# A change to a kernel

A Trainium2 kernel in raw Bass. Each change is traced through the code before it is run; then its result is given, and at the end why.

## The inputs

From the reference program:

~~~python
D_MODEL = 1024
BATCH = 1
SEQ = 256
DEPTH = 1
D_MIX = D_MODEL
GDN_HEADS = 4
GDN_HEAD_DIM = 128
GDN_WIDTH = GDN_HEADS * GDN_HEAD_DIM
CONV_WIDTH = 5
CHUNK = 64
SWA_HEADS = 8
SWA_HEAD_DIM = 64
SWA_WIDTH = SWA_HEADS * SWA_HEAD_DIM
DILATION_PATTERNS = ((128, 1), (512, 4), (2048, 16))
BAND_BLOCK = 64
REL_BUCKETS = 32
REL_MAX_DISTANCE = 1024
D_FF = 2816
EPS = 1e-6
NEG_BIG = -1e30
SPLITS = (3 * GDN_WIDTH, GDN_WIDTH, 2 * GDN_HEADS, 2 * GDN_HEADS, 3 * SWA_WIDTH)
N_IN = sum(SPLITS)
DEPTH_2 = 2
CTX_LEN = 256
GRID_W = 64
HALF = 0.5
N_ADA = 9
CONV_CH = 384
CONV_K = 31
N_HEADS = 8
Q_LORA = 384
KV_LORA = 256
QK_NOPE = 64
QK_ROPE = 32
V_DIM = 64
ROPE_AXIS = QK_ROPE // 2
ROPE_BASE = 10000.0
ATTN_SCALE = (QK_NOPE + QK_ROPE) ** -0.5
Q_BLOCK = 128
FOURIER_GROUPS = 4
FOURIER_GROUP_CH = 128
FOURIER_WIDTH = FOURIER_GROUPS * FOURIER_GROUP_CH
MIX_WIDTH = 2 * CONV_CH + Q_LORA + KV_LORA + QK_ROPE + FOURIER_WIDTH
N_BRANCH = 3
_drawn_inputs = setup_inputs
def setup_inputs(seed=0):
    out = dict(first_inputs(seed))
    for name, value in second_inputs(seed + 1).items():
        if name != "x":
            out[name + "_2"] = value
    return out
def setup_inputs(seed=0):
    import zlib
    import numpy as np
    out = dict(_drawn_inputs(seed))
    spreads = {}
    factors = {'ffn1_norm': 5.448,
     'mix_norm': 4.137,
     'gdn_norm_w': 6.761,
     'q_norm_w': 8.0,
     'k_norm_w': 8.0,
     'rel_bias': 3.091,
     'ffn2_norm': 7.583,
     'final_norm': 2.769,
     'ctx_2': 4.593,
     'g_ffn1_2': 8.0,
     'g_mix_2': 8.0,
     'b_dw_2': 33.544,
     'ln_g_conv_2': 44.355,
     'ln_b_conv_2': 47.88,
     'b_pw_conv_2': 31.231,
     'g_qnorm_2': 8.0,
     'w_uq_2': 2.726,
     'g_kvnorm_2': 8.0,
     'b_fourier_2': 34.124,
     'b_bgate_2': 23.101,
     'g_ffn2_2': 8.0,
     'g_final_2': 7.767}
    for name, (base, spread) in spreads.items():
        noise = np.random.default_rng([zlib.crc32(name.encode()), seed]).standard_normal(out[name].shape)
        drawn = base * np.exp(spread * noise) if base else spread * noise
        out[name] = jnp.asarray(drawn.astype(out[name].dtype))
    for name, factor in factors.items():
        out[name] = (out[name] * factor).astype(out[name].dtype)
    return out
~~~

## The kernel

This version passes the check below. Parts that the changes do not touch are left out, as marked.

~~~python
import math
from contextlib import ExitStack
import numpy as np
import concourse.bass as bass
from concourse import mybir
F32 = mybir.dt.float32
F32R = mybir.dt.float32r
ALU = mybir.AluOpType
ACT = mybir.ActivationFunctionType
AX = mybir.AxisListType.X
D, T, FF = 1024, 256, 2816
NF = FF // 128
# ... lines 13 to 18 stand in the diff
         ("ln_b", 3), ("b_pw", 8), ("g_q", 3), ("g_kv", 2), ("b_f", 8), ("b_bg", 24)]
def columns():
    at, out = 0, {}
    for name, n in COLS1 + [(f"{name}{l}", n) for l in range(2) for name, n in COLS2] + [("g_final", 8), ("cc", 16)]:
        out[name] = (at, n)
# ... lines 24 to 59 stand in the diff
        for m in range(8):
            yield [(f"wbg{l}", k, 128 * m, 128) for k in range(8)]
            yield [(f"wbg{l}", k, 1024 + 128 * m, 128) for k in range(8)]
            yield [(f"wbg{l}", k, 2048 + 128 * m, 128) for k in range(8)]
            yield [(f"wpw{l}", k, 128 * m, 128) for k in range(3)] + [(f"wo{l}", k, 128 * m, 128) for k in range(4)]
# ... lines 65 to 71 stand in the diff
        unit, n = [], 0
        for p in group:
            if n + p[3] > UC:
                units.append((at, n, unit))
                at, unit, n = at + 128 * n, [], 0
            unit.append((p, n))
            n += p[3]
        units.append((at, n, unit))
# ... lines 80 to 95 left out
def const_blocks2():
    out = {}
    rot = np.zeros((128, 128))
    for a in range(2):
        for i in range(8):
            lo, hi = 64 + 16 * a + i, 64 + 16 * a + 8 + i
# ... lines 102 to 125 left out
    def __init__(self, ap):
        self.ap, self.free, self.held = ap, [], False
    def done(self, *toks):
        self.free, self.held = list(toks), False
class Ring:
    def __init__(self, aps):
        self.slots, self.n = [Slot(a) for a in aps], 0
    def get(self):
        while self.slots[self.n % len(self.slots)].held:
            self.n += 1
            assert not all(s.held for s in self.slots)
        s = self.slots[self.n % len(self.slots)]
        self.n += 1
        s.held = True
        return s
def rounds(gens, width):
    gens, active = iter(gens), []
    while True:
        while len(active) < width:
            g = next(gens, None)
            if g is None:
                break
            active.append(g)
        if not active:
            return
        for g in list(active):
            if next(g, active) is active:
                active.remove(g)
        yield
def run(*gens, width=3):
    for _ in rounds(gens, width):
        pass
def beside(main, *others):
    run(main, *others, width=1 + len(others))
class Prog:
    def __init__(self, nc, stack):
        self.nc, self.stack = nc, stack
        self.q = {e: [] for e in ("pe", "act", "dve", "pool", "sp")}
        self.count = dict.fromkeys(self.q, 0)
        self.seen = {}
        self.sems = {}
        self.table = None
        for e in ("pe", "act", "dve", "pool"):
            self.sem(e)
    def sem(self, name):
        if name not in self.sems:
            self.sems[name] = self.stack.enter_context(self.nc.semaphore("s_" + name))
            self.count[name] = 0
        return name
    def wait(self, e, toks):
        for t in toks:
# ... lines 177 to 182 left out
            if self.seen.get((e, name), 0) < value:
                self.seen[e, name] = value
                self.q[e].append(lambda eng, s=self.sems[name], v=value: eng.wait_ge(s, v))
    def do(self, e, fn, *toks, sig=True):
        self.wait(e, toks)
        if sig:
            self.count[e] += 1
            self.q[e].append(lambda eng, s=self.sems[e]: fn(eng).then_inc(s, 1))
        else:
            self.q[e].append(fn)
        return (e, self.count[e])
    def dma(self, out, in_, name, *toks, e="sp"):
        self.wait(e, toks)
        self.sem(name)
# ... lines 197 to 208 stand in the diff
    def ts(self, e, out, a, s1, s2, op0, op1, *toks):
        if s2 is None:
            return self.do(e, lambda g: g.tensor_scalar(out, a, s1, None, op0), *toks)
        return self.do(e, lambda g: g.tensor_scalar(out, a, s1, s2, op0, op1), *toks)
    def stt(self, out, a, s, b, op0, op1, *toks):
        return self.do("dve", lambda g: g.scalar_tensor_tensor(out=out, in0=a, scalar=s, in1=b, op0=op0, op1=op1), *toks)
# ... lines 215 to 222 left out
    def mm(self, out, w, x, start, stop, *toks, sig=None):
        return self.do("pe", lambda g: g.matmul(out, w, x, start=start, stop=stop), *toks,
                       sig=stop if sig is None else sig)
    def tr(self, out, in_, ident, *toks, sig=True):
        return self.do("pe", lambda g: g.transpose(out, in_, ident), *toks, sig=sig)
    def flush(self):
        nc, q = self.nc, self.q
        with nc.Block() as block:
            @block.sync
            def _(eng):
# ... lines 233 to 235 left out
            def _(eng):
# ... lines 237 to 239 left out
            def _(eng):
# ... lines 241 to 243 left out
            def _(eng):
# ... lines 245 to 247 left out
            def _(eng):
                for f in q["pe"]:
                    f(eng)
class Weights:
    def __init__(self, P, dram):
        self.P, self.dram = P, dram
        self.units, _ = plan()
        e = P.stack.enter_context
        self.raw = e(P.nc.sbuf_tensor("w_raw", [128, NR, UC], F32))
        self.hi = e(P.nc.sbuf_tensor("w_hi", [128, NH, UC], F32R))
        self.lo = e(P.nc.sbuf_tensor("w_lo", [128, NH, UC], F32R))
        self.loaded, self.raw_free, self.landed = 0, {}, {}
        self.nsplit, self.split_tok, self.pe_done = 0, {}, {}
# ... lines 261 to 270 stand in the diff
        self.landed[u] = self.P.dma(self.raw[:, u % NR, 0:n], src, f"w{u % NR}", free)
        self.loaded += 1
    def split(self):
        u = self.nsplit
# ... lines 275 to 289 stand in the diff
        assert p == key, (p, key)
        u, m, last = self.u, p[3], self.i == len(ps) - 1
# ... lines 292 to 304 stand in the diff
        program(P, nc, stack, wstream, cols, consts, consts2, bias, xin, out, taps or {}, stop)
        P.flush()
def program(P, nc, stack, wstream, cols, consts, consts2, bias, xin, out, taps, stop):
    ent = stack.enter_context
    def sb(name, shape, dt=F32, st=None):
        return (st or stack).enter_context(nc.sbuf_tensor(name, shape, dt))
    W = Weights(P, wstream)
    X = sb("X", [128, 8, 512])
    UH, UL = sb("UH", [128, 8, 512], F32R), sb("UL", [128, 8, 512], F32R)
    COL, ncol = columns()
    PC = sb("PC", [128, ncol])
    C1 = sb("C1", [128, 256])
    ident, ones = C1[:, 0:128], C1[:, 128:256]
    tmp = sb("TMP", [128, 7, 512])
    TM = Ring([tmp[:, i, :] for i in range(7)])
    ssb = sb("SSB", [128, 3, 512])
    SSR, RBR = Ring([ssb[:, 0, :]]), Ring([ssb[:, i, :] for i in (1, 2)])
    small = sb("SMALL", [128, 8, 8])
    SM = Ring([small[:, i, :] for i in range(8)])
    MOD = sb("MOD", [128, 2, 72, 2])
    MP = GP = Ring([ent(nc.psum_tensor(f"B{i}", [128, 512], F32))[:] for i in range(8)])
    def col(name, k=0, n=1):
        at, _ = COL[name]
        return PC[:, at + k:at + k + n]
    xload = P.dma(X[:], xin.rearrange("p (c t) -> p c t", c=8), "x")
    cload = P.dma(PC[:], cols, "cols")
    c1load = P.dma(C1[:], consts[:, 0:256], "c1")
    tapped = []
    def tap(name, ap, *toks):
        if name in taps:
            tapped.append(P.dma(taps[name], ap, "tap_" + name, *toks))
        if stop == name:
            P.wait("sp", tapped)
            P.flush()
            P.q = {e: [] for e in P.q}
# ... lines 340 to 346 stand in the diff
            wh, wl, ready, last = W.next(key)
            first, end = i == 0, i == len(keys) - 1
            P.mm(ps, wh, xh(i), first, False, ready, *toks, g.free, each and each[i], sig=False)
            P.mm(ps, wh, xl(i), False, False, sig=False)
            t = P.mm(ps, wl, xh(i), False, end, sig=end or last)
            if last:
                W.release(t)
        return g, ps, t
    def cut(hi, lo, src, *toks):
        a = P.act(hi, src, ACT.Copy, *toks)
        b = P.tt("dve", lo, src, hi.bitcast(F32), ALU.subtract, a)
# ... lines 358 to 378 stand in the diff
    def rsqrt(out_, ps, scale, *toks):
        a = P.act(out_, ps, ACT.Ln, *toks, scale=scale, bias=EPS)
        return P.act(out_, out_, ACT.Exp, a, scale=-0.5), a
    def norm_to_u(r, rtok, gcol, n, *toks):
        ready = []
        for k in range(8):
            t = TM.get()
# ... lines 386 to 388 left out
            ready.append(c)
        r.done(a)
        return ready
    def ada_to_u(r, rtok, A, B, n, *toks):
        ready = []
        for k in range(8):
# ... lines 395 to 401 stand in the diff
            ready.append(d)
        r.done(a)
        return ready
    uh = lambda n, s=0: (lambda k: UH[:, k, s:s + n])
    ul = lambda n, s=0: (lambda k: UL[:, k, s:s + n])
    def ffn(pre, n, ready, gate, tag):
        with ExitStack() as st:
            HH, HL = sb("HH" + tag, [128, NF, n], F32R, st), sb("HL" + tag, [128, NF, n], F32R, st)
# ... lines 410 to 417 stand in the diff
                gg.done(a)
                b = P.tt("dve", h, h, pu, ALU.mult, a, tu)
                gu.done(b)
# ... lines 421 to 426 stand in the diff
                                lambda k: HL[:, k, :], 128, n, each=cuts)
                xt = add_to_x(m, ps, n, gate, t)
                g.done(xt)
                stat.add(X[:, m, 0:n], xt)
            return stat, xt
    def add_to_x(m, ps, n, gate, tok):
        if gate is None:
            return P.stt(X[:, m, 0:n], ps, 0.5, X[:, m, 0:n], ALU.mult, ALU.add, tok)
        for s in range(n // 256):
# ... lines 436 to 441 stand in the diff
    r, rt = stat.rsqrt(D)
# ... lines 443 to 451 stand in the diff
    for m in range(8):
        g, ps, t = gemm([("wout", k, 128 * m, 128) for k in range(8)], uh(256), ul(256), 128, 256, oready)
        a = P.tt("dve", X[:, m, 0:256], X[:, m, 0:256], ps, ALU.add, t)
# ... lines 455 to 472 stand in the diff
        def tile(name, shape, dt=F32):
            return sb(name, shape, dt, st)
        CN = tile("CN", [128, 18 * 128])
        old = every("pe", "act", "dve")
        cn = P.dma(CN[:], consts[:, 256:2560], "cn", old, e="pool")
# ... lines 478 to 480 left out
        CQ = tile("CQ", [128, 12, 256])
        ZG = tile("ZG", [128, 4, 256])
        KT, VT = tile("KT", [128, 2, 512]), tile("VT", [128, 2, 512])
# ... lines 484 to 506 stand in the diff
                c = P.act(CQ[:, j, :], o, ACT.Silu, b, old)
                acc.done(c)
                done[j] = c
            def gates(h):
                g, ps, t = gemm(win(128 * (12 + h)), uh(256), ul(256), 128, 256)
                yield
                zts.append(P.act(ZG[:, h, :], ps, ACT.Silu, t))
# ... lines 514 to 519 stand in the diff
                for k in range(8):
                    wh, wl, rdy, _ = pc[k]
                    x = slice(128 * i, 128 * i + 128)
                    o = g.ap[:, 16 * i:16 * i + 16]
                    P.mm(o, UH[:, k, x], wh, k == 0, False, rdy, g.free, sig=False)
                    P.mm(o, UH[:, k, x], wl, False, False, sig=False)
                    t = P.mm(o, UL[:, k, x], wh, False, k == 7)
# ... lines 527 to 547 left out
        with ExitStack() as s2:
# ... lines 549 to 620 left out
            def band(c):
                o, pts = None, []
                for h in (2 * c, 2 * c + 1):
# ... lines 624 to 664 left out
                    o = o or MP.get()
                    for kc in range(2):
                        t = P.mm(o.ap[b:b + 64, 0:256], VB[:, kc, 64 * h:64 * h + 64], pt.ap[:, kc, :],
                                 kc == 0, kc == 1, ev, vb, o.free)
                    pt.done(t)
# ... lines 670 to 677 stand in the diff
        h4 = lambda ap: ap.rearrange("p (h c) -> p h c", h=4)
        bc = lambda ap: ap.unsqueeze(1).broadcast_to([128, 4, 128])
        cb = lambda ap: ap.unsqueeze(2).broadcast_to([128, 4, 128])
        hs = lambda ap, h: ap[:, 128 * h:128 * h + 128]
        S = [CQ[:, 8 + 2 * d:10 + 2 * d, :].rearrange("p a b -> p (a b)") for d in range(2)]
# ... lines 683 to 688 left out
        def delta(order, d):
# ... lines 690 to 755 left out
            VB_, KD, VN, WT = Y, UL_, T_, UU
            yield
            vbt = P.tt("dve", h4(VB_), h4(VT[:, i, :]), cb(bcol), ALU.mult, kv, ze)
            if order == 1:
# ... lines 760 to 764 left out
                wt = P.act(WT, m.ap, ACT.Copy, e, ul_, scale=-1.0)
# ... lines 766 to 784 left out
            for h in range(4):
                e = P.mm(hs(m.ap, h), hs(VN, h), hs(IT, h), True, order == 0, vn, it, m.free)
                if order == 1:
                    e = P.mm(hs(m.ap, h), hs(S[d], h), hs(gq, h), False, True, q, sd)
            yield
            if i not in first_o:
                first_o[i] = P.copy("dve", OS[:, :, ck], h4(m.ap), e)
# ... lines 792 to 798 stand in the diff
            s, m, r = TM.get(), MP.get(), TM.get()
            sq = P.act(s.ap, v, ACT.Square, s.free, first_o[0], first_o[1])
            mt = P.mm(m.ap, ones, s.ap, True, True, sq, m.free)
            e, f = rsqrt(r.ap, m.ap, 1.0 / 128, mt, r.free)
            m.done(f)
            yield
            x2 = s.ap.rearrange("p (a b) -> p a b", a=2)
            u = P.stt(x2, v, col("gdn_norm_w"), r.ap.rearrange("p (a b) -> p a b", a=2), ALU.mult, ALU.mult, e, mt)
            r.done(u)
            u = P.tt("dve", x2, x2, ZG[:, 2 * c:2 * c + 2, :], ALU.mult, u, zts)
            _, w = cut(UH[:, 2 * c:2 * c + 2, 0:256], UL[:, 2 * c:2 * c + 2, 0:256], x2, u, uq)
# ... lines 810 to 880 stand in the diff
    sq = every("act")
    for k in range(8):
# ... lines 883 to 889 stand in the diff
    with ExitStack() as st:
        def tile(name, shape, dt=F32, s=None):
            return sb(name + L, shape, dt, s or st)
        old = every("pe", "act", "dve", "pool")
        CVH, CVL = tile("CVH", [128, 3, n], F32R), tile("CVL", [128, 3, n], F32R)
        ATH, ATL = tile("ATH", [128, 4, n], F32R), tile("ATL", [128, 4, n], F32R)
        win = lambda c: [(f"win{l}", k, c, 128) for k in range(8)]
        with ExitStack() as s3:
# ... lines 898 to 900 left out
            VC = tile("VC", [128, 3, ns, 286], F32, s3)
# ... lines 902 to 909 left out
            PTR = Ring([PTT[:, 0], PTT[:, 1]])
            pads = [P.do("pool", lambda g: g.memset(VC[:, :, :, 0:15], 0.0), old),
                    P.do("pool", lambda g: g.memset(VC[:, :, :, 271:286], 0.0))]
# ... lines 913 to 924 stand in the diff
                acc.append(P.ts("dve", AC[:, c], VC[:, c, :, 0:256], col(f"w_dw{l}", 31 * c), col(f"b_dw{l}", c),
                                ALU.mult, ALU.add, b, pads))
            def taps_():
                for i in range(1, 31):
# ... lines 929 to 936 stand in the diff
                yield
                e = P.mm(m.ap[:, 0:n], ones, s.ap[:, 0:n], True, True, a, m.free)
                s.done(e)
                yield
                stat = Stat(n)
                for c in range(3):
                    acc[c] = P.stt(fl(AC[:, c]), m.ap[:, 0:n], -1.0 / 384, fl(AC[:, c]), ALU.mult, ALU.add, e)
# ... lines 944 to 947 left out
                r, rt = stat.rsqrt(384, TM)
# ... lines 949 to 955 left out
            def latent(nt, base, gname, hi, lo, nn, got):
                stat, toks = Stat(nn), []
# ... lines 958 to 977 left out
            def attention():
# ... lines 979 to 982 left out
                g, ps, t = gemm([(f"wkr{l}", k, 0, 96) for k in range(8)], uh(512), ul(512), 96, 512)
                a = P.copy("dve", KR[:], ps, t, old)
                g.done(a)
                m, sm = MP.get(), SM.get()
                for i in range(4):
                    e = P.tr(m.ap[:, 128 * i:128 * i + 128], rk.ap[:, 128 * i:128 * i + 128], ident, rkt, m.free)
                rc = P.copy("dve", sm.ap[:, 0:4], m.ap.rearrange("p (i c) -> p i c", i=4)[:, :, 0:1].rearrange(
# ... lines 990 to 995 stand in the diff
                    g = GP.get()
                    x = slice(128 * i, 128 * i + 128)
                    for k in range(2):
                        wh, wl, rdy, _ = pc[k]
                        P.mm(g.ap, CKH[:, k, x], wh, k == 0, False, rdy, ckt, g.free, sig=False)
                        P.mm(g.ap, CKH[:, k, x], wl, False, False, sig=False)
                        t = P.mm(g.ap, CKL[:, k, x], wh, False, k == 1)
# ... lines 1003 to 1009 left out
                def head(h):
# ... lines 1011 to 1077 left out
        FOH, FOL = tile("FOH", [128, 4, n], F32R), tile("FOL", [128, 4, n], F32R)
# ... lines 1079 to 1115 left out
        YH, YL = tile("YH", [128, 8, n], F32R), tile("YL", [128, 8, n], F32R)
        yt = []
        for m in range(8):
# ... lines 1119 to 1140 left out
            _, u = cut(YH[:, m, :], YL[:, m, :], v[0], a0, adone)
# ... lines 1142 to 1144 left out
        stat = Stat(n)
# ... lines 1146 to 1151 left out
        mix2.stat = stat
        tap("y2" + L, X[:], a)
def host_arrays(inputs):
    a = {k: np.asarray(v, dtype=np.asarray(v).dtype) for k, v in inputs.items()}
    wt = {"f1g": a["ffn1_w_gate"][0], "f1u": a["ffn1_w_up"][0], "f1d": a["ffn1_w_down"][0],
          "f2g": a["ffn2_w_gate"][0], "f2u": a["ffn2_w_up"][0], "f2d": a["ffn2_w_down"][0],
          "win": a["w_in"][0], "wout": a["w_out"][0]}
    for l in range(2):
# ... lines 1160 to 1166 stand in the diff
        kv = a["w_ukv_2"][l].reshape(256, 8, 128)
        wt[f"wkn{l}"] = np.concatenate([kv[:, :, :64], np.zeros((256, 8, 32), np.float32)], axis=2).reshape(256, 768)
        wt[f"wv{l}"] = kv[:, :, 64:].reshape(256, 512)
    units, total = plan()
    stream = np.empty(total, np.float32)
    for at, n, ps in units:
        u = stream[at:at + 128 * n].reshape(128, n)
# ... lines 1174 to 1195 left out
    for name, (at, n) in COL.items():
# ... lines 1197 to 1199 left out
    bias = np.ascontiguousarray(strip[idx].transpose(0, 2, 1))
    xt = a["x"][0].T.reshape(8, 128, 256).transpose(1, 0, 2)
# ... lines 1202 to 1217 left out
~~~

## The check

Each version is built for the chip and then run in the instruction-level simulator with its race detector on. The run must end, and the outputs must be finite and agree with the reference within bounds. A version can fail by a data race, a semaphore race, a deadlock, NaN or inf, wrong values, a read of memory that it has not written, or a refusal by the build. The simulator fills memory that was never written with NaN and refuses most reads of bytes that still belong to an earlier tile.

## Change 1, to the kernel above

~~~diff
--- before.py
+++ after.py
@@ -13,6 +13,8 @@
 EPS = 1e-6
 UC = 1024
 NR, NH, AHEAD = 4, 3, 2
+FILL = {"mix1": 5, "swa": 28, "gdn": 13, "f2": 6, "f10": 6, "conv0": 8, "lat0": 2, "head0": 4, "f20": 0, "f11": 6,
+        "conv1": 6, "lat1": 2, "head1": 1, "f21": 6}
 COLS1 = [("ffn1_norm", 8), ("mix_norm", 8), ("ffn2_norm", 8), ("final_norm", 8), ("conv_w", 60),
          ("gdn_norm_w", 1), ("q_norm_w", 1), ("k_norm_w", 1), ("dt_bias", 8), ("a_log", 8)]
 COLS2 = [("b_ada", 72), ("g_ffn1", 8), ("g_mix", 8), ("g_ffn2", 8), ("w_dw", 93), ("b_dw", 3), ("ln_g", 3),
@@ -24,36 +26,48 @@
         at += n
     return out, at
 def pieces():
+    adas = iter([(l, m, k) for l in range(2) for m in range(18) for k in range(0, 8, 2)])
+    def fill(n, name):
+        for l, m, k in [next(adas) for _ in range(n)]:
+            yield [(f"{name}{l}", k, 512 * m, 512), (f"{name}{l}", k + 1, 512 * m, 512)]
     def ffn(p):
-        for j in range(NF):
+        yield [(p + x, k, 0, 128) for k in range(8) for x in "gu"]
+        for j in range(1, NF):
             yield [(p + "g", k, 128 * j, 128) for k in range(8)]
             yield [(p + "u", k, 128 * j, 128) for k in range(8)]
         for m in range(8):
             yield [(p + "d", k, 128 * m, 128) for k in range(NF)]
     yield from ffn("f1")
-    for j in range(12):
+    yield from fill(FILL["mix1"], "adr")
+    yield [("win", k, 128 * j, 128) for k in range(8) for j in range(2)]
+    for j in range(2, 12):
         yield [("win", k, 128 * j, 128) for k in range(8)]
     for j in range(12, 16):
         yield [("win", k, 128 * j, 128) for k in range(8)]
     yield [("win", k, 2048, 16) for k in range(8)]
     for j in range(12):
         yield [("win", k, 2064 + 128 * j, 128) for k in range(8)]
-    for l in range(2):
-        for m in range(18):
-            yield [(f"ada{l}", k, 512 * m, 512) for k in range(8)]
+    yield from fill(FILL["swa"], "ada")
+    yield from fill(FILL["gdn"], "adr")
     for m in range(8):
         yield [("wout", k, 128 * m, 128) for k in range(8)]
+    yield from fill(FILL["f2"], "adr")
     yield from ffn("f2")
     for l in range(2):
+        yield from fill(FILL[f"f1{l}"], "adr")
         yield from ffn(f"f1{l}")
-        for c in range(3):
+        yield from fill(FILL[f"conv{l}"], "adr")
+        yield [(f"win{l}", k, c, 128) for k in range(8) for c in (384, 0)]
+        for c in range(1, 3):
             yield [(f"win{l}", k, 384 + 128 * c, 128) for k in range(8)]
             yield [(f"win{l}", k, 128 * c, 128) for k in range(8)]
         for j in range(5):
+            yield from fill(FILL[f"lat{l}"], "adr")
             yield [(f"win{l}", k, 768 + 128 * j, 128) for k in range(8)]
         yield [(f"wkr{l}", k, 0, 96) for k in range(8)]
         yield [(f"wv{l}", k, 0, 512) for k in range(2)]
         for h in range(8):
+            yield from fill(FILL[f"head{l}"], "adr")
             yield [(f"wuq{l}", k, 96 * h, 96) for k in range(3)] + [(f"wkn{l}", k, 96 * h, 96) for k in range(2)]
         for j in range(4):
             yield [(f"win{l}", k, 1440 + 128 * j, 128) for k in range(8)]
@@ -65,7 +79,9 @@
             yield [(f"wf{l}", k, 128 * m, 128) for k in range(4)]
         for m in range(8):
             yield [(f"wout{l}", k, 128 * m, 128) for k in range(8)]
+        yield from fill(FILL[f"f2{l}"], "adr")
         yield from ffn(f"f2{l}")
+    assert next(adas, None) is None
 def plan():
     units, at = [], 0
     for group in pieces():
@@ -197,12 +213,15 @@
         self.count[name] += 16
         self.q[e].append(lambda eng, s=self.sems[name]: eng.dma_start(out, in_).then_inc(s, 16))
         return (name, self.count[name])
+    def exp_table(self):
+        if self.table != "exp":
+            self.q["act"].append(lambda eng: eng.preload_act_table_set("natural_log_exp_and_others"))
+        self.table = "exp"
     def act(self, out, in_, f, *toks, **kw):
-        if f in (ACT.Exp, ACT.Ln, ACT.Silu, ACT.Sigmoid):
-            table = "natural_log_exp_and_others" if f in (ACT.Exp, ACT.Ln) else f
-            if table != self.table and table != f:
-                self.q["act"].append(lambda eng: eng.preload_act_table_set(table))
-            self.table = table
+        if f in (ACT.Exp, ACT.Ln):
+            self.exp_table()
+        elif f in (ACT.Silu, ACT.Sigmoid):
+            self.table = f
         return self.do("act", lambda g: g.activation(out, in_, f, **kw), *toks)
     def tt(self, e, out, a, b, op, *toks):
         return self.do(e, lambda g: g.tensor_tensor(out, a, b, op), *toks)
@@ -261,10 +280,13 @@
         self.u, self.i = 0, 0
         for _ in range(NR):
             self.load()
+    def kind(self, u):
+        return self.units[u][2][0][0][0][:3] if u < len(self.units) else None
+    def pump(self):
+        while self.loaded < len(self.units) and self.loaded - NR in self.raw_free:
+            self.load()
     def load(self):
         u = self.loaded
-        if u >= len(self.units):
-            return
         at, n, _ = self.units[u]
         src = bass.AP(tensor=self.dram.tensor, offset=at, ap=[[n, 128], [1, n]])
         free = self.raw_free[u - NR] if u >= NR else None
@@ -275,15 +297,18 @@
         if u >= len(self.units):
             return
         s, n = u % NH, self.units[u][1]
+        if self.kind(u) == "adr":
+            self.nsplit += 1
+            return
         raw, hi, lo = self.raw[:, u % NR, 0:n], self.hi[:, s, 0:n], self.lo[:, s, 0:n]
         reader = self.pe_done[u - NH] if u >= NH else None
         a = self.P.act(hi, raw, ACT.Copy, self.landed[u], reader)
-        pool = self.units[u][2][0][0][0].startswith("ada") and u % 5 < 2
+        pool = self.kind(u) == "ada" and u % 5 < 2
         b = self.P.tt("pool" if pool else "dve", lo, raw, hi.bitcast(F32), ALU.subtract, a)
         self.split_tok[u] = b
         self.raw_free[u] = b
         self.nsplit += 1
-        self.load()
+        self.pump()
     def next(self, key):
         at, n, ps = self.units[self.u]
         p, c = ps[self.i]
@@ -292,13 +317,19 @@
         if self.i == 0:
             while self.nsplit < min(u + AHEAD + 1, len(self.units)):
                 self.split()
-        out = (self.hi[:, u % NH, c:c + m], self.lo[:, u % NH, c:c + m], self.split_tok[u], last)
+        if self.kind(u) == "adr":
+            out = (self.raw[:, u % NR, c:c + m], None, self.landed[u], last)
+        else:
+            out = (self.hi[:, u % NH, c:c + m], self.lo[:, u % NH, c:c + m], self.split_tok[u], last)
         self.i += 1
         if last:
             self.u, self.i, self.last = u + 1, 0, u
         return out
     def release(self, tok):
         self.pe_done[self.last] = tok
+        if self.kind(self.last) == "adr":
+            self.raw_free[self.last] = tok
+            self.pump()
 def build(nc, wstream, cols, consts, consts2, bias, xin, out, taps=None, stop=None):
     with ExitStack() as stack:
         P = Prog(nc, stack)
@@ -340,7 +371,20 @@
             P.flush = lambda: None
     def every(*engines):
         return [(e, P.count[e]) for e in engines]
+    def pair(keys, n, ready):
+        ada.fill()
+        gs = [GP.get(), GP.get()]
+        for i, key in enumerate(keys):
+            g, k = gs[i % 2], i // 2
+            wh, wl, rdy, last = W.next(key)
+            P.mm(g.ap[:, 0:n], wh, UH[:, k, 0:n], k == 0, False, rdy, g.free, ready[k], sig=False)
+            P.mm(g.ap[:, 0:n], wh, UL[:, k, 0:n], False, False, sig=False)
+            t = P.mm(g.ap[:, 0:n], wl, UH[:, k, 0:n], False, k == 7, sig=True)
+            if last:
+                W.release(t)
+        return [(g, g.ap[:, 0:n], t) for g in gs]
     def gemm(keys, xh, xl, m, n, *toks, each=None):
+        ada.fill()
         g = GP.get()
         ps = g.ap[0:m, 0:n]
         for i, key in enumerate(keys):
@@ -358,21 +402,30 @@
         return a, b
     class Stat:
         def __init__(self, n):
-            self.s, self.n, self.tok = SSR.get(), n, None
+            self.s, self.n, self.tok, self.late = SSR.get(), n, None, None
         def add(self, ap, *toks):
             if self.tok is None:
                 self.tok = P.act(self.s.ap[:, 0:self.n], ap, ACT.Square, self.s.free, *toks)
                 return self.tok
+            self.settle()
             t = TM.get()
             a = P.act(t.ap[:, 0:self.n], ap, ACT.Square, t.free, *toks)
-            self.tok = P.tt("dve", self.s.ap[:, 0:self.n], self.s.ap[:, 0:self.n], t.ap[:, 0:self.n], ALU.add,
-                            a, self.tok)
-            t.done(self.tok)
+            self.late = (t, a)
             return a
-        def rsqrt(self, count, ring=RBR):
+        def settle(self):
+            if self.late:
+                t, a = self.late
+                self.tok = P.tt("dve", self.s.ap[:, 0:self.n], self.s.ap[:, 0:self.n], t.ap[:, 0:self.n], ALU.add,
+                                a, self.tok)
+                t.done(self.tok)
+        def rsqrt(self, count, ring=RBR, before=0):
             m, r, n = MP.get(), ring.get(), self.n
-            a = P.mm(m.ap[:, 0:n], ones, self.s.ap[:, 0:n], True, True, self.tok, m.free, c1load)
+            t, a = self.late
+            P.mm(m.ap[:, 0:n], ones, self.s.ap[:, 0:n], True, False, self.tok, m.free, c1load)
+            ada.fill(before)
+            a = P.mm(m.ap[:, 0:n], ones, t.ap[:, 0:n], False, True, a)
             self.s.done(a)
+            t.done(a)
             b, m_free = rsqrt(r.ap[:, 0:n], m.ap[:, 0:n], 1.0 / count, a, r.free)
             m.done(m_free)
             return r, b
@@ -395,7 +448,7 @@
             t = TM.get()
             for s in range(n // 256):
                 c = slice(256 * s, 256 * s + 256)
-                a = P.stt(t.ap[:, c], X[:, k, c], A(k, s), r.ap[:, c], ALU.mult, ALU.mult, rtok, t.free)
+                a = P.stt(t.ap[:, c], X[:, k, c], A(k, s), r.ap[:, c], ALU.mult, ALU.mult, rtok, t.free, list(toks))
                 b = P.act(UH[:, k, c], t.ap[:, c], ACT.Identity, a, *toks, bias=B(k, s))
                 d = P.stt(UL[:, k, c], t.ap[:, c], B(k, s), UH[:, k, c].bitcast(F32), ALU.add, ALU.subtract, b)
             t.done(d)
@@ -410,8 +463,11 @@
             cuts = []
             old = every("pe", "act", "dve", "pool")
             for j in range(NF):
-                gg, pg, tg = gemm([(pre + "g", k, 128 * j, 128) for k in range(8)], uh(n), ul(n), 128, n, each=ready)
-                gu, pu, tu = gemm([(pre + "u", k, 128 * j, 128) for k in range(8)], uh(n), ul(n), 128, n)
+                if j == 0:
+                    (gg, pg, tg), (gu, pu, tu) = pair([(pre + x, k, 0, 128) for k in range(8) for x in "gu"], n, ready)
+                else:
+                    gg, pg, tg = gemm([(pre + "g", k, 128 * j, 128) for k in range(8)], uh(n), ul(n), 128, n)
+                    gu, pu, tu = gemm([(pre + "u", k, 128 * j, 128) for k in range(8)], uh(n), ul(n), 128, n)
                 t = TM.get()
                 h = t.ap[:, 0:n]
                 a = P.act(h, pg, ACT.Silu, tg, t.free)
@@ -421,6 +477,7 @@
                 c, d = cut(HH[:, j, :], HL[:, j, :], h, b, old)
                 t.done(d)
                 cuts.append(d)
+            P.exp_table()
             stat = Stat(n)
             for m in range(8):
                 g, ps, t = gemm([(pre + "d", k, 128 * m, 128) for k in range(NF)], lambda k: HH[:, k, :],
@@ -436,6 +493,7 @@
             c = slice(256 * s, 256 * s + 256)
             a = P.stt(X[:, m, c], ps[:, c], gate(m, s), X[:, m, c], ALU.mult, ALU.add, tok)
         return a
+    ada = Modulation(P, W, MP, MOD, col, TM, sb, ident, cload, c1load, cut)
     stat = Stat(256)
     for k in range(8):
         stat.add(X[:, k, 0:256], xload)
@@ -443,9 +501,9 @@
     ready = norm_to_u(r, rt, lambda k: col("ffn1_norm", k), 256)
     stat, xt = ffn("f1", 256, ready, None, "a")
     tap("x1", X[:, :, 0:256], xt)
-    r, rt = stat.rsqrt(D)
+    r, rt = stat.rsqrt(D, before=FILL["mix1"] // 2)
     ready = norm_to_u(r, rt, lambda k: col("mix_norm", k), 256, every("pe"))
-    mix1(P, nc, stack, sb, W, gemm, cut, rsqrt, tap, every, col, TM, MP, GP, SM, RBR, SSR, X, UH, UL, uh, ul,
+    mix1(P, nc, stack, sb, W, gemm, pair, ada, cut, rsqrt, tap, every, col, TM, MP, GP, SM, RBR, SSR, X, UH, UL, uh, ul,
          ready, consts, bias, ident, ones, cload, c1load, MOD)
     stat = Stat(256)
     oready = every("act", "dve")
@@ -455,18 +513,18 @@
         g.done(a)
         stat.add(X[:, m, 0:256], a)
     tap("x2", X[:, :, 0:256], a)
-    r, rt = stat.rsqrt(D)
+    r, rt = stat.rsqrt(D, before=FILL["f2"] // 2)
     ready = norm_to_u(r, rt, lambda k: col("ffn2_norm", k), 256, every("pe"))
     stat, xt = ffn("f2", 256, ready, None, "b")
-    r, rt = stat.rsqrt(D)
+    r, rt = stat.rsqrt(D, before=FILL["f10"] // 2)
     old = every("act")
     for k in range(8):
         a = P.stt(X[:, k, 0:256], X[:, k, 0:256], col("final_norm", k), r.ap[:, 0:256], ALU.mult, ALU.mult, rt, old, xt)
     r.done(a)
     tap("x3", X[:, :, 0:256], a)
-    block2(P, nc, stack, sb, W, gemm, cut, rsqrt, tap, every, col, TM, MP, GP, SM, RBR, SSR, X, UH, UL, uh, ul,
+    block2(P, nc, stack, sb, W, gemm, pair, ada, cut, rsqrt, tap, every, col, TM, MP, GP, SM, RBR, SSR, X, UH, UL, uh, ul,
            consts2, ident, ones, MOD, Stat, ffn, ada_to_u, add_to_x, a, out)
-def mix1(P, nc, stack, sb, W, gemm, cut, rsqrt, tap, every, col, TM, MP, GP, SM, RBR, SSR, X, UH, UL, uh, ul,
+def mix1(P, nc, stack, sb, W, gemm, pair, ada, cut, rsqrt, tap, every, col, TM, MP, GP, SM, RBR, SSR, X, UH, UL, uh, ul,
          ready, consts, bias, ident, ones, cload, c1load, MOD):
     names = list(const_blocks())
     with ExitStack() as st:
@@ -484,23 +542,21 @@
         OS = tile("OS", [128, 4, 256])
         G, BETA = tile("G", [128, 2, 8]), tile("BETA", [128, 2, 8])
         GA = tile("GA", [128, 6, 16])
-        CS, CSR = tile("CSIL", [128, 8, 2]), tile("CSR", [128, 8, 4], F32R)
         win = lambda c, m=128: [("win", k, c, m) for k in range(8)]
-        csi = P.act(CS[:], col("cc", 0, 16).rearrange("p (k v) -> p k v", k=8), ACT.Silu, old, cload)
-        _, csr = cut(CSR[:, :, 0:2], CSR[:, :, 2:4], CS[:], csi)
         with ExitStack() as s2:
             CV = sb("CV", [128, 12, 260], F32, s2)
             pads = [P.do("pool", lambda g: g.memset(CV[:, :, 0:2], 0.0), old),
                     P.do("pool", lambda g: g.memset(CV[:, :, 258:260], 0.0))]
             done, zts = [None] * 12, []
+            first = pair([("win", k, 128 * j, 128) for k in range(8) for j in range(2)], 256, ready)
             def conv(j):
-                g, ps, t = gemm(win(128 * j), uh(256), ul(256), 128, 256, each=ready)
+                g, ps, t = first[j] if j < 2 else gemm(win(128 * j), uh(256), ul(256), 128, 256)
                 a = P.act(CV[:, j, 2:258], ps, ACT.Copy, t, old)
                 g.done(a)
                 yield
                 acc = TM.get()
                 o = acc.ap[:, 0:256]
-                b = P.ts("dve", o, CV[:, j, 0:256], col("conv_w", 5 * j), None, ALU.mult, None, a, acc.free, pads)
+                b = P.act(o, CV[:, j, 0:256], ACT.Copy, a, acc.free, pads, scale=col("conv_w", 5 * j))
                 for i in range(1, 5):
                     b = P.stt(o, CV[:, j, i:i + 256], col("conv_w", 5 * j + i), o, ALU.mult, ALU.add, b)
                 yield
@@ -514,6 +570,7 @@
                 g.done(zts[-1])
             run(*[conv(j) for j in range(12)], *[gates(h) for h in range(4)])
             tap("conv", CQ[:], done)
+            ada.fill()
             pc = [W.next(k) for k in win(2048, 16)]
             g = GP.get()
             for i in range(2):
@@ -670,8 +727,7 @@
                 yield
                 _, u = cut(UH[:, 4 + c, 0:256], UL[:, 4 + c, 0:256], o.ap[:, 0:256], t, uq)
                 o.done(u)
-            ada = modulation(P, W, MP, MOD, col, TM, CSR, csr, ident, cload)
-            beside(rounds([band(c) for c in range(4)], 3), limited(ada, 40))
+            beside(rounds([band(c) for c in range(4)], 3), ada.steps(FILL["swa"]))
             tap("uswa", UH[:, 4:8, 0:256].bitcast(F32), every("act"))
             swa_done = every("act", "dve", "pe", "pool")
         GT_ = tile("GDN", [128, 4, 7, 512])
@@ -792,7 +848,7 @@
             else:
                 first_o[i] = P.tt("dve", OS[:, :, ck], OS[:, :, ck], h4(m.ap), ALU.add, e, first_o[i])
             m.done(first_o[i])
-        beside(rounds([delta(o, d) for o in range(2) for d in range(2)], 4), ada)
+        beside(rounds([delta(o, d) for o in range(2) for d in range(2)], 4), ada.steps(FILL["gdn"] - 5))
         tap("os", OS[:], first_o[0], first_o[1])
         def finish(c):
             v = OS[:, 2 * c:2 * c + 2, :]
@@ -810,71 +866,89 @@
             s.done(w)
         run(finish(0), finish(1))
         tap("ugdn", UH[:, 0:4, 0:256].bitcast(F32), every("act"))
-def limited(gen, n):
-    for _ in range(n):
-        if next(gen, gen) is gen:
+class Modulation:
+    def __init__(self, P, W, MP, MOD, col, TM, sb, ident, cload, c1load, cut):
+        self.P, self.W, self.MP, self.MOD, self.col, self.TM, self.ident = P, W, MP, MOD, col, TM, ident
+        self.cs, self.cr, self.bank, self.late, self.count = sb("CSIL", [128, 8, 4]), sb("CSR", [128, 8, 4], F32R), None, None, 0
+        self.loads = [cload, c1load]
+        zero = P.do("pool", lambda g: g.memset(self.cs[:, :, 2:4], 0.0))
+        a = P.act(self.cs[:, :, 0:2], col("cc", 0, 16).rearrange("p (k v) -> p k v", k=8), ACT.Silu, cload)
+        self.ready = [*cut(self.cr[:, :, 0:2], self.cr[:, :, 2:4], self.cs[:, :, 0:2], a), a, zero]
+    def fill(self, most=1000):
+        P, W = self.P, self.W
+        self.finish()
+        while most and W.kind(W.u) in ("ada", "adr"):
+            most -= 1
+            at = W.units[W.u][2][0][0]
+            l, m, k = int(at[0][3]), at[2] // 512, at[1]
+            self.finish()
+            self.bank = self.bank or self.MP.get()
+            o = self.bank.ap[0:4, :]
+            for i in (k, k + 1):
+                wh, wl, rdy, last = W.next((at[0], i, 512 * m, 512))
+                if wl is None:
+                    t = P.mm(o, self.cs[:, i, :], wh, i == 0, i == 7, rdy, self.ready, self.bank.free, sig=last)
+                else:
+                    P.mm(o, self.cr[:, i, :], wh, i == 0, False, rdy, self.ready, self.bank.free, sig=False)
+                    t = P.mm(o, self.cr[:, i, :], wl, False, i == 7, sig=last)
+            W.release(t)
+            self.count += 1
+            if k == 6:
+                s = self.TM.get()
+                a = P.act(s.ap[0:4, :], o, ACT.Copy, t, s.free)
+                self.bank.done(a)
+                self.bank, self.late = None, (l, m, s, a)
+    def finish(self):
+        if not self.late:
             return
-        yield
-def modulation(P, W, MP, MOD, col, TM, CSR, csr, ident, cload):
-    for l in range(2):
-        for m in range(18):
-            b = MP.get()
-            for k in range(8):
-                wh, wl, rdy, last = W.next((f"ada{l}", k, 512 * m, 512))
-                P.mm(b.ap[0:4, :], CSR[:, k, :], wh, k == 0, False, rdy, csr, b.free, sig=False)
-                t = P.mm(b.ap[0:4, :], CSR[:, k, :], wl, False, k == 7, sig=last)
-                if last:
-                    W.release(t)
-                    if k < 7:
-                        yield
-            s = TM.get()
-            a = P.act(s.ap[0:4, :], b.ap[0:4, :], ACT.Copy, t, s.free)
-            b.done(a)
+        P, (l, m, s, a) = self.P, self.late
+        self.late = None
+        b = self.MP.get()
+        for j in range(4):
+            t = P.tr(b.ap[:, 4 * j:4 * j + 4], s.ap[0:4, 128 * j:128 * j + 128], self.ident[0:4, 0:4], a, b.free,
+                     self.loads)
+        s.done(t)
+        bias = self.col(f"b_ada{l}", 4 * m, 4).unsqueeze(2).broadcast_to([128, 4, 2])
+        q = b.ap[:, 0:16].rearrange("p (j v) -> p j v", j=4)
+        o = self.MOD[:, l, 4 * m:4 * m + 4, :]
+        u = P.tt("dve", o, q[:, :, 0:2], bias, ALU.add, t, self.loads)
+        self.done = P.tt("dve", o, o, q[:, :, 2:4], ALU.add, u)
+        b.done(self.done)
+    def steps(self, n):
+        for _ in range(n):
+            self.fill(1)
             yield
-            b = MP.get()
-            for j in range(4):
-                t = P.tr(b.ap[:, 4 * j:4 * j + 4], s.ap[0:4, 128 * j:128 * j + 128], ident[0:4, 0:4], a, b.free)
-            s.done(t)
-            yield
-            bias = col(f"b_ada{l}", 4 * m, 4).unsqueeze(2).broadcast_to([128, 4, 2])
-            q = b.ap[:, 0:16].rearrange("p (j v) -> p j v", j=4)
-            o = MOD[:, l, 4 * m:4 * m + 4, :]
-            u = P.tt("dve", o, q[:, :, 0:2], bias, ALU.add, t, cload)
-            u = P.tt("dve", o, o, q[:, :, 2:4], ALU.add, u)
-            b.done(u)
-def block2(P, nc, stack, sb, W, gemm, cut, rsqrt, tap, every, col, TM, MP, GP, SM, RBR, SSR, X, UH, UL, uh, ul,
+def block2(P, nc, stack, sb, W, gemm, pair, ada, cut, rsqrt, tap, every, col, TM, MP, GP, SM, RBR, SSR, X, UH, UL, uh, ul,
            consts2, ident, ones, MOD, Stat, ffn, ada_to_u, add_to_x, xt, out):
     old = every("pe", "act", "dve", "pool")
     DER = sb("DER", [128, 2, 6, 8, 2])
-    der = []
-    for l in range(2):
-        for i, g in enumerate(("g_ffn1", "g_mix", "g_ffn2")):
-            sc = MOD[:, l, 24 * i + 8:24 * i + 16, :]
-            gv = col(f"{g}{l}", 0, 8).unsqueeze(2).broadcast_to([128, 8, 2])
-            a = P.ts("dve", DER[:, l, i], sc, 1.0, None, ALU.add, None, old)
-            der.append(P.tt("dve", DER[:, l, i], DER[:, l, i], gv, ALU.mult, a))
-            f = 1.0 if i == 1 else 0.5
-            der.append(P.ts("dve", DER[:, l, 3 + i], MOD[:, l, 24 * i + 16:24 * i + 24, :], f, None, ALU.mult, None))
+    def derive(l, i, name):
+        ada.finish()
+        assert ada.count >= 72 * l + 24 * (i + 1)
+        gv = col(f"{name}{l}", 0, 8).unsqueeze(2).broadcast_to([128, 8, 2])
+        a = P.ts("dve", DER[:, l, i], MOD[:, l, 24 * i + 8:24 * i + 16, :], 1.0, None, ALU.add, None, ada.done)
+        b = P.tt("dve", DER[:, l, i], DER[:, l, i], gv, ALU.mult, a)
+        f = 1.0 if i == 1 else 0.5
+        return [b, P.ts("dve", DER[:, l, 3 + i], MOD[:, l, 24 * i + 16:24 * i + 24, :], f, None, ALU.mult, None)]
     A = lambda l, i: (lambda k, s: DER[:, l, i, k, s:s + 1])
     B = lambda l, i: (lambda k, s: MOD[:, l, 24 * i + k, s:s + 1])
     gate = lambda l, i: (lambda k, s: DER[:, l, 3 + i, k, s:s + 1])
-    tap("mod", MOD[:], der)
     stat = Stat(512)
     for k in range(8):
-        stat.add(X[:, k, :], xt, der)
+        stat.add(X[:, k, :], xt)
     for l in range(2):
         n = 512 if l == 0 else 256
-        r, rt = stat.rsqrt(D)
-        ready = ada_to_u(r, rt, A(l, 0), B(l, 0), 512, every("pe"), der)
+        r, rt = stat.rsqrt(D, before=FILL[f"f1{l}"])
+        ready = ada_to_u(r, rt, A(l, 0), B(l, 0), 512, every("pe"), derive(l, 0, "g_ffn1"))
         stat, xt = ffn(f"f1{l}", 512, ready, gate(l, 0), f"c{l}")
         tap(f"y1{l}", X[:], xt)
-        r, rt = stat.rsqrt(D)
-        ready = ada_to_u(r, rt, A(l, 1), B(l, 1), 512, every("pe"))
-        mix2(P, nc, stack, sb, W, gemm, cut, rsqrt, tap, every, col, TM, MP, GP, SM, RBR, X, UH, UL, uh, ul,
+        r, rt = stat.rsqrt(D, before=FILL[f"conv{l}"] // (2 - l))
+        ready = ada_to_u(r, rt, A(l, 1), B(l, 1), 512, every("pe"), derive(l, 1, "g_mix"))
+        mix2(P, nc, stack, sb, W, gemm, pair, ada, cut, rsqrt, tap, every, col, TM, MP, GP, SM, RBR, X, UH, UL, uh, ul,
              consts2, ident, ones, ready, l, n, Stat, add_to_x, gate)
         stat = mix2.stat
-        r, rt = stat.rsqrt(D)
-        ready = ada_to_u(r, rt, A(l, 2), B(l, 2), n, every("pe"))
+        r, rt = stat.rsqrt(D, before=FILL[f"f2{l}"])
+        ready = ada_to_u(r, rt, A(l, 2), B(l, 2), n, every("pe"), derive(l, 2, "g_ffn2"))
         stat, xt = ffn(f"f2{l}", n, ready, gate(l, 2), f"d{l}")
         tap(f"y3{l}", X[:], xt)
     r, rt = stat.rsqrt(D)
@@ -883,7 +957,7 @@
         a = P.stt(X[:, k, 0:256], X[:, k, 0:256], col("g_final", k), r.ap[:, 0:256], ALU.mult, ALU.mult, rt, sq, xt)
         o = P.dma(out[:, 256 * k:256 * k + 256], X[:, k, 0:256], "out", a)
     P.wait("sp", [o])
-def mix2(P, nc, stack, sb, W, gemm, cut, rsqrt, tap, every, col, TM, MP, GP, SM, RBR, X, UH, UL, uh, ul,
+def mix2(P, nc, stack, sb, W, gemm, pair, ada, cut, rsqrt, tap, every, col, TM, MP, GP, SM, RBR, X, UH, UL, uh, ul,
          consts2, ident, ones, ready, l, n, Stat, add_to_x, gate):
     ns = n // 256
     L = str(l)
@@ -913,12 +987,13 @@
             sv = lambda ap: ap.rearrange("p (s t) -> p s t", s=ns)
             fl = lambda ap: ap.rearrange("p s t -> p (s t)")
             acc = []
+            first = pair([(f"win{l}", k, c, 128) for k in range(8) for c in (384, 0)], n, ready)
             for c in range(3):
-                g, ps, t = gemm(win(384 + 128 * c), uh(n), ul(n), 128, n, each=ready)
+                g, ps, t = gemm(win(384 + 128 * c), uh(n), ul(n), 128, n) if c else first[0]
                 s = TM.get()
                 a = P.act(s.ap[:, 0:n], ps, ACT.Sigmoid, t, s.free)
                 g.done(a)
-                g, ps, t = gemm(win(128 * c), uh(n), ul(n), 128, n)
+                g, ps, t = gemm(win(128 * c), uh(n), ul(n), 128, n) if c else first[1]
                 b = P.tt("dve", VC[:, c, :, 15:271], sv(s.ap[:, 0:n]), sv(ps), ALU.mult, a, t, old)
                 g.done(b)
                 s.done(b)
@@ -929,8 +1004,7 @@
                     for c in range(3):
                         acc[c] = P.stt(AC[:, c], VC[:, c, :, i:i + 256], col(f"w_dw{l}", 31 * c + i), AC[:, c],
                                        ALU.mult, ALU.add, acc[c])
-                    if i % 2 == 0:
-                        yield
+                    yield
                 s, m = TM.get(), MP.get()
                 a = P.tt("dve", s.ap[:, 0:n], fl(AC[:, 0]), fl(AC[:, 1]), ALU.add, acc, s.free)
                 a = P.tt("dve", s.ap[:, 0:n], s.ap[:, 0:n], fl(AC[:, 2]), ALU.add, a)
@@ -990,6 +1064,7 @@
                     "p i c -> p (i c)"), e, sm.free)
                 m.done(rc)
                 yield
+                ada.fill()
                 pc = [W.next((f"wv{l}", k, 0, 512)) for k in range(2)]
                 vt = []
                 for i in range(4):
@@ -1160,7 +1235,8 @@
         for f in (1, 2):
             wt[f"f{f}{l}g"], wt[f"f{f}{l}u"], wt[f"f{f}{l}d"] = (
                 a[f"w1_ffn{f}_2"][l], a[f"w3_ffn{f}_2"][l], a[f"w2_ffn{f}_2"][l])
-        wt[f"ada{l}"], wt[f"win{l}"], wt[f"wpw{l}"] = a["w_ada_2"][l], a["w_in_2"][l], a["w_pw_conv_2"][l]
+        wt[f"ada{l}"] = wt[f"adr{l}"] = a["w_ada_2"][l]
+        wt[f"win{l}"], wt[f"wpw{l}"] = a["w_in_2"][l], a["w_pw_conv_2"][l]
         wt[f"wuq{l}"], wt[f"wo{l}"], wt[f"wf{l}"] = a["w_uq_2"][l], a["w_o_mla_2"][l], a["w_fourier_2"][l]
         wt[f"wbg{l}"], wt[f"wout{l}"] = a["w_bgate_2"][l], a["w_out_2"][l]
         wt[f"wkr{l}"] = np.concatenate([np.zeros((1024, 64), np.float32), a["w_in_2"][l][:, 1408:1440]], axis=1)
~~~

### Trace

1. Hunks in order.
- `FILL` is new. `pieces()` interleaves ada/adr units and pairs the first groups.
- `exp_table` is split out of `act`.
- `Weights` gains `kind`, `pump`, a raw path for "adr", and a `release` that frees raw.
- `pair` is new and takes two PSUM banks. `gemm` calls `ada.fill()`.
- `Stat` keeps one square in `late`, holding a TM slot. `rsqrt` becomes a two-matmul group.
- `ada_to_u` passes `list(toks)` to its first stt.
- `ffn` uses `pair` at j = 0 and preloads the exp table.
- mix1 loses CS/CSR, uses `pair`, and does its first tap on ACT with `scale=col(...)`.
- `Modulation` replaces the generator, with CSIL and CSR [128,8,4] now permanent.
- `derive` replaces the `der` loop. mix2 uses `pair`, yields at each tap, and calls `ada.fill()` before wv.
- The host array gains "adr".

2. Do the fills add up? 5+28+13+6+6+8 = 66; lat0 2·5 = 10 gives 76; head0 4·8 = 32 gives 108; f20 0; f11 6 gives 114; conv1 6 gives 120; lat1 10 gives 130; head1 8 gives 138; f21 6 gives 144. `adas` yields 2·18·4 = 144, so `assert next(adas, None) is None` holds. Each fill group is 2·512 = 1024 = UC, exactly one unit.

3. Weight ring. When unit U is opened, `split` runs to U+2 and needs `landed[U+2]`, hence `raw_free[U-2]`. If U-2 is adr, `release` set that key and called `pump`; if not, its split set it.
With U adr and U+1, U+2 split early, `pump` stops at `self.loaded - NR in raw_free` until U is released, then loads U+4, U+5 and U+6. First trip: loaded = 4, and split(0) sets key 0, so unit 4 loads. At the end, `self.loaded < len(self.units)` stops it.
`reader = pe_done[u - NH]` for u = U+2 is U-1, already released. If U-1 was adr, its PE token is later than that of the unit that last used the hi slot. The Trainium skill says MATMULs complete in program order, so that token covers the older reads.

4. Could a DMA overwrite raw while PE reads it? The adr matmul waits on `rdy` = `landed[u]`, and the next load into slot u%4 waits on `raw_free[u]` = the PE token of the second piece (`sig=last`). Each slot has its own semaphore, and its next DMA follows that token, so no wait can be met by the other transfer.

5. Mixed groups. After 5 adr units, m = 1 has k = 0,1 from the raw path and k = 2.. from the split path, in one bank. The raw path uses `self.cs[:, i, :]`: columns 0:2 hold silu, 2:4 are zeroed by the pool memset. Rows 2,3 therefore gain 0. The split path adds hi in rows 0,1 and lo in rows 2,3. `finish` sums `q[:, :, 0:2]` and `q[:, :, 2:4]`, right for any mixture.
Start is set only at i == 0 and stop at i == 7, on either path. Both operands of the raw matmul are F32. `self.ready` contains both cut tokens, the Silu token and the memset token. Other groups opened meanwhile sit in other banks, since the bank stays held, so no clearing of has_written bits reaches it.

6. Are MOD values ready? `derive` calls `ada.finish()` and then asserts the count.
- (0,0): 5+28+13+6+6 = 58 ≥ 24.
- (0,1): 58 + 8//2 = 62 ≥ 48.
- (0,2): 108 ≥ 72.
- (1,0): 114 ≥ 96.
- (1,1): `before` = 6//1 = 6 gives 120 ≥ 120. Unit 119 has k == 6, so its late copy is finished first.
- (1,2): 138 + 6 = 144 ≥ 144.
ACT reads B from MOD after `*toks`, which holds the DVE tokens of derive, later than `ada.done`. DVE reads A after `list(toks)`. That argument is a list of lists; how `wait` unwraps it stands in omitted lines.

7. Consumption against stream. `ada.steps(28)` takes the 28 ada units, and `steps(8)` takes 8 of 13; the first wout gemm's `ada.fill()` takes the other 5. The mix1 fill takes 2 in rsqrt and 3 in `pair`. A half-used unit such as wuq+wkn has kind "wuq", so a second gemm on it does not fill. The direct `W.next` calls for win(2048) and wv now follow `ada.fill()`. Whether the head body opens its unit through gemm is in omitted lines.

8. `pair`: 16 pieces of 128 make two full units, with last at i = 7 and 15, both released with signalled tokens. Keys alternate as the group does ("gu", j 0/1, 384/0). Both results carry the final t, which covers both banks. `ready[k]` is waited before UH/UL chunk k, and later gemms need no `each` because PE has already waited. In mix2, first[0] is column 384 (the Sigmoid gate) and first[1] is column 0, as used.

9. Stat. `settle` folds the previous square before each new one; the last goes in through the second matmul. First add sets tok, the second sets late, the last stays late: sum = s + t, none counted twice, since `late` is replaced at each add after settle. Every visible use adds at least two tiles. The first matmul has stop False; fills between use other banks. `t.done(a)` and `self.s.done(a)` use the signalled PE token.

10. ACT first tap: `P.act(o, CV[:, j, 0:256], ACT.Copy, a, acc.free, pads, scale=col(...))`. The Trainium skill allows a [128,1] pointer scale. ACT has waited on cload in Modulation's Silu. DVE reads CV and the pads after b, whose issuer waited on them. The removed `b_ada` wait is replaced by `self.loads`.

11. Tables. `exp_table` emits the preload after the last Silu of ffn; only Copy, Square, Ln or Exp follow until a Silu, Sigmoid or the like, which had no explicit preload before either. The Trainium skill says the back end places a load before an activation that needs one.

12. Rings. The held extras include one bank (`self.bank`) and up to two TM slots (`ada.late`, `Stat.late`). The old generator also held a bank and a slot over yields. In mix2 they are new, next to heads in omitted lines; `assert not all(s.held ...)` would fire if 7 TM slots or 8 banks were held. Per-tap yields put the conv Stat near round 32 rather than 17, moving it away from early latents that share the one SSR slot. Nothing printed shows exhaustion.

13. Space. In the 512-wide ffn: weights 40960, X 16384, UH/UL 32768, TMP 14336, SSB 6144, SMALL 256, MOD 1152, C1 1024, DER 768, PC 621·4 = 2484, HH/HL 90112, CSIL/CSR 256: 206644 against about 208 KiB. It fits. mix2 grows by 256 bytes; its total cannot be formed.

14. Deadlock: every wait names a token recorded earlier in trace order, and every queue keeps that order, so no cycle can arise.

15. Weighing. No fault was followed to a failure. The riskiest new access is PE's read of raw weights, closed by `self.raw_free[self.last] = tok` and `landed[u]`. What remains is ring exhaustion among the omitted head lines and the nested wait list. The forecast is a pass.

Verdict before the run: it passes the check (chance of passing: 83 in 100).

### Result

The version passed the check.

## Why change 1 passed

A near version failed with a data race:

~~~text
RaceCondition: Single-core race (core 0)
READ(DER) without proper synchronization with prior op WRITE(DER) which is DVE instruction #699, but this READ is only synchronized with DVE instructions through #698.
Prior Instruction I-6412 : DVE TensorTensor wait:S[s_dve]>=666 out=[dt.float32@DER_set:[[192, 128], [1, 16]]] in=[dt.float32@DER_set:[[192, 128], [1, 16]], dt.float32@PC_set+183:[[621, 128], [1, 8], [0, 2]]] op=AluOpType.mult  update:S[s_dve]++1
[cut]
~~~

From that version to this one:

~~~diff
--- before.py
+++ after.py
@@ -449,5 +449,5 @@
             for s in range(n // 256):
                 c = slice(256 * s, 256 * s + 256)
-                a = P.stt(t.ap[:, c], X[:, k, c], A(k, s), r.ap[:, c], ALU.mult, ALU.mult, rtok, t.free)
+                a = P.stt(t.ap[:, c], X[:, k, c], A(k, s), r.ap[:, c], ALU.mult, ALU.mult, rtok, t.free, list(toks))
                 b = P.act(UH[:, k, c], t.ap[:, c], ACT.Identity, a, *toks, bias=B(k, s))
                 d = P.stt(UL[:, k, c], t.ap[:, c], B(k, s), UH[:, k, c].bitcast(F32), ALU.add, ALU.subtract, b)
~~~

The weakest place is the first read of `DER` in `ada_to_u`. `derive` writes `DER[:, l, i]` with a DVE `tensor_tensor`, and the first `P.stt(... A(k, s) ...)` reads it on the same DVE queue as its scalar, with only the gate's `P.ts` of `derive` between them. Before the change, `stat.add(X[:, k, :], xt, der)` made the first squares wait for `der`, so `rtok` (ACT after PE after those squares) already covered it. Now `derive` is traced after `stat.rsqrt`, so `rt` says nothing about `DER`. `list(toks)` carries `[b, ...]` into the DVE wait.

The near version lacks only that argument, and ACT's `*toks` came one instruction too late. Its message names the write: a TensorTensor mult into `DER` with `PC_set+183`. That offset is `g_ffn1` of layer 0 (111 columns of `COLS1`, then 72 of `b_ada0`), hence `derive(0, 0, "g_ffn1")`. The read was ordered only through #698, the write being #699.

The deciding rule is in the message, and a skill page agrees: program order on VectorE does not make a read after a write safe, and a [P,1] result used as the next op's scalar operand was read stale on trn2. That measurement is of two consecutive ops, and the page says that one intervening DVE op removed the stale read; here the gate's `P.ts` stands between, so the page does not show that this read would be stale on a chip. The near version was not run on one.

The trace in hindsight. The forecast was right. Step 6 reached the deciding line, "DVE reads A after `list(toks)`", but did not say that `rtok` had stopped covering `DER`. Step 15 instead named the raw-weight read as riskiest.

False: step 11, "only Copy, Square, Ln or Exp follow"; `ada_to_u` also issues `ACT.Identity`, which the skill places in every table set as filler.

The fill counts (144) and the byte sum (206644) recount correctly. Steps 6, 7, 12 and 13 leaned on left-out lines: the nested wait list, the head body, ring use and the mix2 total. The pass settles these for the simulator.

To carry over. When a small derived tensor's computation moves later than the statistic whose token used to cover it, check that each reader, including one on the writer's own VectorE queue, is covered by a wait from which the new write's completion follows, or by an explicit drain.
